# A change to a kernel

A Trainium2 kernel in Tile. Each change is traced through the code before it is run; then its result is given, and at the end why.

## The reference

~~~python
import numpy as np
def setup_inputs():
    batch, heads, seq, dim = 8, 12, 512, 64
    return {
        "Q": np.random.randn(batch, heads, seq, dim).astype(np.float32),
        "K": np.random.randn(batch, heads, seq, dim).astype(np.float32),
        "V": np.random.randn(batch, heads, seq, dim).astype(np.float32),
    }
def reference(Q: np.ndarray, K: np.ndarray, V: np.ndarray) -> np.ndarray:
    Q_feat = np.maximum(0, Q)
    K_feat = np.maximum(0, K)
    KV = np.einsum('bhkd,bhkv->bhdv', K_feat, V)
    K_sum = np.sum(K_feat, axis=2)
    numerator = np.einsum('bhqd,bhdv->bhqv', Q_feat, KV)
    denominator = np.einsum('bhqd,bhd->bhq', Q_feat, K_sum)
    return (numerator / (denominator[:, :, :, None] + 1e-10)).astype(np.float32)
import numpy as _np_drawn
_drawn = setup_inputs
def setup_inputs():
    _np_drawn.random.seed(103631162)
    return _drawn()
~~~

## The kernel

This version passes the check below.

~~~python
from concourse import mybir
import concourse.bass as bass
import concourse.tile as tile
def kernel_body(
    tc: tile.TileContext,
    Q: bass.AP,
    K: bass.AP,
    V: bass.AP,
    out: bass.AP,
):
    nc = tc.nc
    B, H, S, D = Q.shape
    assert D == 64
    P = 128
    D1, D4 = D + 1, D + 4
    R = S * 4 // P
    RQ = 2 * R
    U = RQ // 2
    NO = B * H // 8
    assert NO * 8 == B * H and R == 16
    RING = 6
    NOUT = 11
    RUNS = (1,) * 11
    fp32 = mybir.dt.float32
    bf16 = mybir.dt.bfloat16
    Act = mybir.ActivationFunctionType
    Alu = mybir.AluOpType
    PE, PL, VE, AC, SP = nc.tensor, nc.gpsimd, nc.vector, nc.scalar, nc.sync
    def view(X):
        return X.rearrange("b h s d -> (b h s d)").rearrange("(n p f) -> n p f", p=P, f=RQ * D)
    Qr, Kr, Vr, Or = view(Q), view(K), view(V), view(out)
    def sb(name, shape, dt):
        return nc.alloc_sbuf_tensor(name, shape, dt)[:]
    handles = []
    def sems(*names):
        new = [nc.alloc_semaphore(n) for n in names]
        handles.extend(new)
        return new
    ident = sb("ident", [P, P], bf16)
    ident32 = sb("ident32", [P, P], fp32)
    mask_k = sb("mask_k", [P, 2], fp32)
    mask_v = sb("mask_v", [P, 2], fp32)
    mask_h = sb("mask_h", [P, 8, 2], fp32)
    k_all = sb("k_all", [P, RING, RQ, D], bf16)
    v_all = sb("v_all", [P, RING, RQ, D], bf16)
    q_all = sb("q_all", [P, RING + 1, U * P], bf16)
    o_all = sb("o_all", [P, NOUT, RQ, D], fp32)
    o_sb = [o_all[:, i] for i in range(NOUT)]
    k8, v8 = o_sb[0], o_sb[1]
    q_sb = sb("q_sb", [P, U, P], bf16)
    qt_sb = sb("qt_sb", [P, U, P], bf16)
    kf = [sb(f"kf{i}", [P, R, 2, D], bf16) for i in range(2)]
    vo_all = sb("vo", [P, 2, R, 2, D4], bf16)
    vo = [vo_all[:, i] for i in range(2)]
    kvd = sb("kvd", [P, 8, 2 * D1], bf16)
    ot = sb("ot", [P, U, 8, 16], fp32)
    own = sb("own", [P, U, 8, 2], fp32)
    den = sb("den", [P, RQ], fp32)
    rec = [sb(f"rec{i}", [P, RQ], fp32) for i in range(2)]
    ps_kv = nc.alloc_psum_tensor("ps_kv", [P, 2, 512], fp32)[:]
    ps_q = [nc.alloc_psum_tensor(f"ps_q{i}", [P, 512], fp32)[:] for i in range(2)]
    ps_o = [nc.alloc_psum_tensor(f"ps_o{i}", [P, 1024], fp32)[:] for i in range(2)]
    ps_den = ps_q[1][:, 0:256].rearrange("p (u h c) -> p u h c", u=U, h=8)
    ALL, LAST = sems("all", "last")
    GONE, = sems("gone")
    ID, STG, PR0, PR1, DEN, NRM0, NRM1, DV = sems(
        "id", "stg", "pr0", "pr1", "den", "nrm0", "nrm1", "dv")
    VC, KVD, OT = sems("vc", "kvd", "ot")
    CQ0, CQ1, CK0, CK1, CB0, CB1, CD, CO0, CO1 = sems(
        "cq0", "cq1", "ck0", "ck1", "cb0", "cb1", "cd", "co0", "co1")
    landed = {}
    stored = sems("st0") * 2 + [ALL] * (NO - 4) + [LAST] * 2
    def land(name):
        landed[name], = sems(name)
        return landed[name]
    PE.addr_align(256, offset=0, max_nops=0)
    for eng, to, X, c in ((SP, k8, Kr, "k0"), (AC, v8, Vr, "v0")):
        d = eng.dma_start(out=to.rearrange("p r d -> p (r d)"), in_=X[0]).then_inc(land(c), 16)
        tc.no_tile_sem_insts.add(d.ins.name)
    tc.close()
    tc.compile()
    PL.addr_align(128, offset=112, max_nops=0)
    VE.addr_align(128, offset=120, max_nops=0)
    PL.dma_start(out=q_all[:, RING], in_=Qr[0], single_packet=True).then_inc(land("q0"), 16)
    run_of = {0: 0}
    def slot(o):
        return (o - 1) % RING if o > 0 else RING
    def load(o, n):
        last, to = o + n - 1 - RING, slot(o)
        for X, tile_, c, freed in ((Kr, k_all, "k", PR1), (Vr, v_all, "v", VC), (Qr, q_all, "q", None)):
            if last > 0 and freed:
                PL.wait_ge(freed, last + 1)
            t = tile_ if c == "q" else tile_.rearrange("p n r d -> p n (r d)")
            PL.dma_start(out=t[:, to:to + n], in_=X[o:o + n].rearrange("n p f -> p n f"),
                         single_packet=True).then_inc(land(f"{c}{o}"), 16)
        for i in range(o, o + n):
            run_of[i] = o
    def buf(o):
        return (o + 1) % NOUT
    def store(eng, o):
        eng.wait_ge(NRM1, o + 2)
        eng.dma_start(out=Or[o], in_=o_sb[buf(o)].rearrange("p r d -> p (r d)")).then_inc(stored[o], 16)
    def store_pair(o):
        PL.wait_ge(NRM1, o + 3)
        PL.dma_start(out=Or[o:o + 2].rearrange("n p f -> p n f"),
                     in_=o_all[:, buf(o):buf(o) + 2].rearrange("p n r d -> p n (r d)"),
                     single_packet=True).then_inc(stored[o], 16)
    PL.memset(ident, 0.0).then_inc(ID, 1)
    PL.wait_ge(ID, 1)
    PL.affine_select(out=ident, in_=ident, compare_op=Alu.not_equal, fill=1.0, base=0,
                     pattern=[[-1, P]], channel_multiplier=1).then_inc(ID, 1)
    o = 1
    for n in RUNS:
        load(o, n)
        o += n
    assert o == NO
    for i in range(0, NO - 2, 2):
        store_pair(i)
    PL.sem_inc(GONE, 1)
    for i in range(NO - 2, NO):
        store(SP, i)
    seen = set()
    def arrived(eng, c, o):
        s = landed[f"{c}{run_of[o]}"]
        if (eng.engine, s.num) not in seen:
            seen.add((eng.engine, s.num))
            eng.wait_ge(s, 16)
    def back(j):
        for v in range(8):
            t = PE.transpose(ps_o[j][:, P * v:P * v + P], ot[:, 8 * j + v].rearrange("p h c -> p (h c)"), ident32)
        t.then_inc((CB0, CB1)[j], 1)
    def into(i):
        PE.wait_ge(STG, i)
        for j in range(2):
            if j:
                PE.wait_ge(DEN, i)
            dst = ps_q[j].bitcast(bf16).rearrange("p (u f) -> p u f", u=U // 2)
            for u in range(U // 2):
                if j and u == U // 2 - 1:
                    PE.wait_ge(VC, i)
                t = PE.transpose(dst[:, u], q_sb[:, j * (U // 2) + u], ident)
            t.then_inc((CQ0, CQ1)[j], 1)
        for g in range(2):
            PE.wait_ge((PR0, PR1)[g], i)
            for r in range(R):
                for half in range(2):
                    rows = slice(64 * half, 64 * half + 64)
                    t = PE.matmul(ps_kv[:, half, 0:2 * (D + 2)].rearrange("p (t d) -> p t d", t=2),
                                  kf[g][rows, r].rearrange("p s d -> p (s d)"), vo[g][rows, r, :, 1:D4 - 1],
                                  start=(g == 0 and r == 0), stop=(g == 1 and r == R - 1), skip_group_check=True)
            t.then_inc((CK0, CK1)[g], 1)
    def turn(i):
        with PE.If(i < NO + 1):
            into(i)
        PE.wait_ge(OT, i)
        back(0)
        back(1)
        PE.wait_ge(KVD, i)
        for u in range(U):
            t = PE.matmul(ps_den[:, u], qt_sb[:, u], kvd[:, :, 0:2 * D1:2 * D1 - 1],
                          start=True, stop=True, skip_group_check=True)
        t.then_inc(CD, 1)
        q = qt_sb.rearrange("p u (h c) -> p u h c", h=8)
        for j in range(2):
            PE.wait_ge((NRM0, NRM1)[j], i)
            ps = ps_o[j].rearrange("p (h u c) -> p h u c", h=4, u=U)
            for h in range(4):
                t = PE.matmul(ps[:, h], kvd[:, 4 * j + h, 1:2 * D + 1], q[:, :, 4 * j + h, :],
                              start=True, stop=True, skip_group_check=True)
            t.then_inc((CO0, CO1)[j], 1)
    with PE.Fori(1, NO + 2) as i:
        turn(i)
    def v_rows(o, g):
        rows = slice(R * g, R * g + R)
        return v_all[:, slot(o), rows] if o > 0 else v8[:, rows]
    def k_rows(o, g):
        rows = slice(R * g, R * g + R)
        return k_all[:, slot(o), rows] if o > 0 else k8[:, rows]
    def v_scalar(o):
        arrived(AC, "v", o)
        if o == 0:
            AC.wait_ge(ID, 5)
        AC.activation(vo[0][:, :, 1, 2:D + 2], v_rows(o, 0), Act.Copy, scale=mask_v[:, 1:2]).then_inc(VC, 1)
    v_scalar(0)
    for o in range(NO):
        for j in range(2):
            AC.wait_ge((CQ0, CQ1)[j], o + 1)
            AC.activation(qt_sb[:, j * (U // 2):(j + 1) * (U // 2)],
                          ps_q[j].bitcast(bf16).rearrange("p (u f) -> p u f", u=U // 2), Act.Relu)
        AC.wait_ge(CK1, o + 1)
        for s in range(2):
            for c in range(2):
                t = AC.copy(
                    kvd[64 * c:64 * c + 64, s::2, c * D1:c * D1 + D1].rearrange("p (g t) d -> p g t d", t=2),
                    ps_kv[64 * s:64 * s + 64, :, 0:2 * (D + 2)].rearrange(
                        "p g (t d) -> p g t d", t=2)[:, :, :, c:c + D1])
        t.then_inc(KVD, 1)
        if o + 1 < NO:
            v_scalar(o + 1)
        for j in range(2):
            AC.wait_ge((CO0, CO1)[j], o + 1)
            t = AC.copy(ot[:, :, 4 * j:4 * j + 4],
                        ps_o[j].rearrange("p (h u c) -> p u h c", h=4, u=U))
        t.then_inc(OT, 1)
    AC.wait_ge(KVD, NO)
    AC.wait_ge(DEN, NO + 1)
    AC.sem_inc(KVD, 1)
    def prep(o, g):
        arrived(VE, "k", o)
        for s in range(2):
            VE.tensor_scalar(kf[g][:, :, s, :], k_rows(o, g), scalar1=0.0,
                             scalar2=mask_k[:, s:s + 1], op0=Alu.max, op1=Alu.mult)
        arrived(VE, "v", o)
        for t in range(1 + g):
            if t and o:
                VE.wait_ge(DV, 2 * o + DV0)
            x = VE.tensor_scalar(vo[g][:, :, t, 2:D + 2], v_rows(o, g), scalar1=mask_v[:, t:t + 1],
                                 scalar2=None, op0=Alu.mult)
        x.then_inc((PR0, PR1)[g], 1)
    def stage(o):
        arrived(VE, "q", o)
        VE.tensor_copy(q_sb.rearrange("p u f -> p (u f)"), q_all[:, slot(o)]).then_inc(STG, 1)
    def norm(o):
        dst = o_sb[buf(o)]
        if o >= NOUT:
            VE.wait_ge(stored[o - NOUT], 16)
        if o == NO - 1:
            VE.wait_ge(DV, 2 * o + 2 + DV0)
        if o == 0:
            VE.wait_ge(VC, 1)
        for j in range(2):
            rs = slice(R * j, R * j + R)
            VE.wait_ge((CB0, CB1)[j], o + 2)
            VE.tensor_tensor(dst[:, rs], ps_o[j].rearrange("p (r d) -> p r d", d=D),
                             rec[o % 2][:, rs].unsqueeze(2).to_broadcast([P, R, D]),
                             op=Alu.mult).then_inc((NRM0, NRM1)[j], 1)
    def denominators(o):
        VE.wait_ge(CD, o + 1)
        VE.scalar_tensor_tensor(
            own.rearrange("p u h c -> p u (h c)"), ps_den.rearrange("p u h c -> p u (h c)"), 1e-10,
            mask_h.rearrange("p h c -> p (h c)").unsqueeze(1).to_broadcast([P, U, 16]),
            op0=Alu.add, op1=Alu.mult).then_inc(DEN, 1)
        VE.wait_ge(DEN, o + 2)
        VE.tensor_reduce(out=den.rearrange("p (u c) -> p u c", c=2), in_=own.rearrange("p u h c -> p u c h"),
                         op=Alu.add, axis=mybir.AxisListType.X).then_inc(DV, 1)
        VE.wait_ge(DV, 2 * o + 1 + DV0)
        VE.reciprocal(rec[o % 2], den).then_inc(DV, 1)
    VE.memset(kvd.rearrange("p h d -> p (h d)").bitcast(fp32), 0.0).then_inc(DEN, 1)
    VE.memset(ot.rearrange("p u h c -> p (u h c)"), 0.0).then_inc(OT, 1)
    VE.wait_ge(ID, 2)
    VE.tensor_copy(ident32, ident).then_inc(ID, 1)
    VE.wait_ge(ID, 3)
    VE.tensor_reduce(out=mask_v, in_=ident32.rearrange("p (a t b) -> p t a b", a=2, t=2),
                     op=Alu.add, axis=mybir.AxisListType.XY).then_inc(ID, 1)
    VE.tensor_reduce(out=mask_k, in_=ident32.rearrange("p (t s b) -> p s t b", t=4, s=2),
                     op=Alu.add, axis=mybir.AxisListType.XY).then_inc(NRM0, 1)
    VE.tensor_reduce(out=mask_h, in_=ident32.rearrange("p (h b) -> p h b", h=8).unsqueeze(2).to_broadcast([P, 8, 2, 16]),
                     op=Alu.add, axis=mybir.AxisListType.X).then_inc(NRM1, 1)
    VE.wait_ge(ID, 4)
    VE.tensor_copy(vo_all.rearrange("p g r t d -> p (g r) t d")[:, :, :, 1:D4 - 1][:, :, :, 0:D + 2:D1],
                   mask_v.unsqueeze(1).unsqueeze(3).to_broadcast([P, 2 * R, 2, 2])).then_inc(ID, 1)
    DV0 = 0
    VE.wait_ge(ID, 5)
    prep(0, 0)
    prep(0, 1)
    stage(0)
    for o in range(NO):
        if o + 1 < NO:
            VE.wait_ge(CK0, o + 1)
            prep(o + 1, 0)
            stage(o + 1)
        if o > 0:
            norm(o - 1)
        denominators(o)
        if o + 1 < NO:
            prep(o + 1, 1)
    norm(NO - 1)
    SP.wait_ge(CO1, NO + 1)
    SP.wait_ge(GONE, 1)
    used = sorted(s.num for s in handles if s.num not in (ALL.num, LAST.num))
    assert used == list(range(used[0], used[-1] + 1))
    SP.sem_clear(range(used[0], used[-1] + 1))
    SP.wait_ge(ALL, 16 * (NO - 4) // 2)
    SP.wait_ge(LAST, 32)
    SP.sem_clear(range(ALL.num, LAST.num + 1))
_INS = ['Q', 'K', 'V']
_OUTS = [((8, 12, 512, 64), 'float32')]
def kernel(**inputs):
    import numpy as _np
    import concourse.bacc as _bacc
    import concourse.tile as _tile
    from concourse import mybir as _mybir
    from concourse.bass_utils import run_bass_kernel_spmd as _run
    nc = _bacc.Bacc("TRN2", target_bir_lowering=False, num_devices=1)
    arrays, args = {}, []
    for name in _INS:
        a = _np.ascontiguousarray(inputs[name])
        if a.dtype.kind in "iu":
            a = a.astype(_np.int64)
        arrays[f"in_{name}_dram"] = a
        args.append(nc.dram_tensor(f"in_{name}_dram", a.shape, _mybir.dt.from_np(a.dtype), kind="ExternalInput").ap())
    for i, (shape, dtype) in enumerate(_OUTS):
        dt = _mybir.dt.from_np(_np.dtype(dtype))
        args.append(nc.dram_tensor(f"out_{i}_dram", shape, dt, kind="ExternalOutput").ap())
    with _tile.TileContext(nc) as tc:
        kernel_body(tc, *args)
    r = _run(nc, [arrays], core_ids=[0])
    got = tuple(r.results[0][f"out_{i}_dram"] for i in range(len(_OUTS)))
    return got[0]
~~~

## The check

Each version is built for the chip and then run in the instruction-level simulator with its race detector on. The run must end, and the outputs must be finite and agree with the reference within bounds. A version can fail by a data race, a semaphore race, a deadlock, NaN or inf, wrong values, a read of memory that it has not written, or a refusal by the build. The simulator fills memory that was never written with NaN and refuses most reads of bytes that still belong to an earlier tile. Tile gives a tile its slot at its first write; tiles of one tag take their slots in the order in which the code first writes them, while other ready work may be reordered; a deadlock over slots is found when the kernel is built. The race detector takes semaphore waits and drains, with what follows from them, as order. Queue order serves between TensorE's matmuls and transposes, except in the row-tile case below; on another engine it does not order a compute instruction's write after an earlier compute instruction's read, whatever the distance. It also counts as data races, when nothing orders them, two engines on one PSUM bank and 32-partition quadrant, reads included; two matmuls from different row tiles of one tiling mode into one bank and quadrant; and two Pool instructions in which different Q7 cores both read or both write the same 16 partitions, the cores being counted from each operand's start partition. A wait on an engine's compute instruction covers its earlier compute instructions. Most reads of SBUF or PSUM bytes last written under another tensor's name are refused, padding included.

## Change 1, to the kernel above

~~~diff
--- before.py
+++ after.py
@@ -98,10 +98,10 @@
     def buf(o):
         return (o + 1) % NOUT
     def store(eng, o):
-        eng.wait_ge(NRM1, o + 2)
+        eng.wait_ge(NRM1, o + 3)
         eng.dma_start(out=Or[o], in_=o_sb[buf(o)].rearrange("p r d -> p (r d)")).then_inc(stored[o], 16)
     def store_pair(o):
-        PL.wait_ge(NRM1, o + 3)
+        PL.wait_ge(NRM1, o + 4)
         PL.dma_start(out=Or[o:o + 2].rearrange("n p f -> p n f"),
                      in_=o_all[:, buf(o):buf(o) + 2].rearrange("p n r d -> p n (r d)"),
                      single_packet=True).then_inc(stored[o], 16)
@@ -150,11 +150,6 @@
                                   start=(g == 0 and r == 0), stop=(g == 1 and r == R - 1), skip_group_check=True)
             t.then_inc((CK0, CK1)[g], 1)
     def turn(i):
-        with PE.If(i < NO + 1):
-            into(i)
-        PE.wait_ge(OT, i)
-        back(0)
-        back(1)
         PE.wait_ge(KVD, i)
         for u in range(U):
             t = PE.matmul(ps_den[:, u], qt_sb[:, u], kvd[:, :, 0:2 * D1:2 * D1 - 1],
@@ -168,6 +163,11 @@
                 t = PE.matmul(ps[:, h], kvd[:, 4 * j + h, 1:2 * D + 1], q[:, :, 4 * j + h, :],
                               start=True, stop=True, skip_group_check=True)
             t.then_inc((CO0, CO1)[j], 1)
+        with PE.If(i < NO + 1):
+            into(i)
+        PE.wait_ge(OT, i)
+        back(0)
+        back(1)
     with PE.Fori(1, NO + 2) as i:
         turn(i)
     def v_rows(o, g):
@@ -179,7 +179,7 @@
     def v_scalar(o):
         arrived(AC, "v", o)
         if o == 0:
-            AC.wait_ge(ID, 5)
+            AC.wait_ge(ID, 4)
         AC.activation(vo[0][:, :, 1, 2:D + 2], v_rows(o, 0), Act.Copy, scale=mask_v[:, 1:2]).then_inc(VC, 1)
     v_scalar(0)
     for o in range(NO):
@@ -198,13 +198,10 @@
         if o + 1 < NO:
             v_scalar(o + 1)
         for j in range(2):
-            AC.wait_ge((CO0, CO1)[j], o + 1)
+            AC.wait_ge((CO0, CO1)[j], o + 2)
             t = AC.copy(ot[:, :, 4 * j:4 * j + 4],
                         ps_o[j].rearrange("p (h u c) -> p u h c", h=4, u=U))
         t.then_inc(OT, 1)
-    AC.wait_ge(KVD, NO)
-    AC.wait_ge(DEN, NO + 1)
-    AC.sem_inc(KVD, 1)
     def prep(o, g):
         arrived(VE, "k", o)
         for s in range(2):
@@ -235,7 +232,7 @@
                              rec[o % 2][:, rs].unsqueeze(2).to_broadcast([P, R, D]),
                              op=Alu.mult).then_inc((NRM0, NRM1)[j], 1)
     def denominators(o):
-        VE.wait_ge(CD, o + 1)
+        VE.wait_ge(CD, o + 2)
         VE.scalar_tensor_tensor(
             own.rearrange("p u h c -> p u (h c)"), ps_den.rearrange("p u h c -> p u (h c)"), 1e-10,
             mask_h.rearrange("p h c -> p (h c)").unsqueeze(1).to_broadcast([P, U, 16]),
@@ -245,22 +242,23 @@
                          op=Alu.add, axis=mybir.AxisListType.X).then_inc(DV, 1)
         VE.wait_ge(DV, 2 * o + 1 + DV0)
         VE.reciprocal(rec[o % 2], den).then_inc(DV, 1)
-    VE.memset(kvd.rearrange("p h d -> p (h d)").bitcast(fp32), 0.0).then_inc(DEN, 1)
+    VE.memset(qt_sb.rearrange("p u f -> p (u f)").bitcast(fp32), 0.0)
+    VE.memset(kvd.rearrange("p h d -> p (h d)").bitcast(fp32), 0.0).then_inc(KVD, 1)
     VE.memset(ot.rearrange("p u h c -> p (u h c)"), 0.0).then_inc(OT, 1)
     VE.wait_ge(ID, 2)
-    VE.tensor_copy(ident32, ident).then_inc(ID, 1)
-    VE.wait_ge(ID, 3)
+    VE.tensor_copy(ident32, ident).then_inc(DEN, 1)
+    VE.wait_ge(DEN, 1)
     VE.tensor_reduce(out=mask_v, in_=ident32.rearrange("p (a t b) -> p t a b", a=2, t=2),
                      op=Alu.add, axis=mybir.AxisListType.XY).then_inc(ID, 1)
     VE.tensor_reduce(out=mask_k, in_=ident32.rearrange("p (t s b) -> p s t b", t=4, s=2),
-                     op=Alu.add, axis=mybir.AxisListType.XY).then_inc(NRM0, 1)
+                     op=Alu.add, axis=mybir.AxisListType.XY).then_inc(NRM0, 2)
     VE.tensor_reduce(out=mask_h, in_=ident32.rearrange("p (h b) -> p h b", h=8).unsqueeze(2).to_broadcast([P, 8, 2, 16]),
-                     op=Alu.add, axis=mybir.AxisListType.X).then_inc(NRM1, 1)
-    VE.wait_ge(ID, 4)
+                     op=Alu.add, axis=mybir.AxisListType.X).then_inc(NRM1, 2)
+    VE.wait_ge(ID, 3)
     VE.tensor_copy(vo_all.rearrange("p g r t d -> p (g r) t d")[:, :, :, 1:D4 - 1][:, :, :, 0:D + 2:D1],
                    mask_v.unsqueeze(1).unsqueeze(3).to_broadcast([P, 2 * R, 2, 2])).then_inc(ID, 1)
     DV0 = 0
-    VE.wait_ge(ID, 5)
+    VE.wait_ge(ID, 4)
     prep(0, 0)
     prep(0, 1)
     stage(0)
@@ -275,7 +273,6 @@
         if o + 1 < NO:
             prep(o + 1, 1)
     norm(NO - 1)
-    SP.wait_ge(CO1, NO + 1)
     SP.wait_ge(GONE, 1)
     used = sorted(s.num for s in handles if s.num not in (ALL.num, LAST.num))
     assert used == list(range(used[0], used[-1] + 1))
~~~

### Trace

1. Hunks in order.
- `store` and `store_pair` raise their `NRM1` thresholds by 1.
- `turn` moves `into(i)` and both `back` calls behind the `ps_den` and `ps_o` matmuls.
- `v_scalar(0)` waits `ID` 4 instead of 5.
- ScalarE waits `CO0/CO1` at o+2; its closing `KVD` and `DEN` waits and `sem_inc(KVD)` go.
- `denominators` waits `CD` at o+2.
- Setup adds a memset of `qt_sb`; the `kvd` memset increments `KVD`, the `ident32` copy increments `DEN`; `mask_k` and `mask_h` increment `NRM0`/`NRM1` by 2; `ID` counts drop by 1.
- SP loses `wait_ge(CO1, NO + 1)`.

2. Constants: NO = 96/8 = 12, R = 16, U = 16. `PE.Fori(1, NO + 2)` runs i = 1..13. Turn i now does denominators and products for o = i-2, `into` for o = i-1, and `back` for o = i-2. Turn 1 works on dummies; turn 13 skips `into`.

3. Does turn 1 read unwritten bytes? It waits `KVD` ≥ 1, given by the VectorE memset of `kvd`. The `qt_sb` memset is earlier on the same engine, so the wait covers it. Both views cover whole tensors: 8·130 = 1040 and 16·128 = 2048 bf16, both even. The dummy matmuls write zeros to `ps_den` and `ps_o`. `back` reads `ot`, zeroed under `OT` ≥ 1, and `ident32`. The latter is written after the `kvd` memset, so `KVD` does not cover it; `PE.wait_ge((NRM0, NRM1)[j], i)` does, since `mask_k` and `mask_h` follow the copy.

4. Turn 1 continued: `into(1)` needs `STG` 1, `DEN` 1 (the `ident32` copy), `VC` 1, `PR0` 1, `PR1` 1, all supplied by setup, `prep(0, ·)`, `stage(0)` and `v_scalar(0)`. `back` brings `CB0/CB1` to 1. ScalarE then fills `qt_sb` after `CQ` and `kvd` after `CK1`, taking `KVD` to 2. Could those writes race the dummy reads or the memsets? `CQ0` comes from a TensorE instruction after the dummy matmuls and after the `KVD` wait, so both are ordered.

5. Turn 2: `KVD` ≥ 2; denominators of o = 0, `CD` = 2; `NRM` ≥ 2 is met by the initial jump to 2; `CO` = 2. VectorE has finished `prep(1,0)` and `stage(1)` after `CK0` ≥ 1, and `denominators(0)` now passes `CD` ≥ 2 and makes `DEN` 2. `into(2)` waits `DEN` ≥ 2 before overwriting `ps_q[1]`, which holds `ps_den`. `VC` 2 comes from `v_scalar(1)`, issued before the `CO` wait, and `PR1` 2 from `prep(1,1)` after `denominators(0)`. ScalarE copies `ot` at `CO` ≥ 2, `OT` = 2, `back` runs, `CB` = 2, `norm(0)` passes and makes `NRM` 3. No cycle here.

6. Middle, VectorE loop o: `norm(o-1)` waits `CB` ≥ o+1, from turn o+1. That turn needs `DEN` o+1 from `denominators(o-1)`, `PR1` o+1 from `prep(o,1)` and `OT` o+1 from ScalarE step o-1; all precede. `denominators(o)` needs turn o+2's head, thus `KVD` o+2 from ScalarE step o, which needs `CK1` ≥ o+1. ScalarE then needs `CO` o+2, behind `NRM` o+2, which `norm(o-1)` has just given.

7. Last: turn 13 waits `KVD` 13 = 1 + 12, `NRM` 13 from `norm(10)`, and `OT` 13 from ScalarE's twelfth step. `norm(11)` waits `CB` ≥ 13. Everything terminates.

8. PSUM reuse. Turn i writes `ps_den` in the bank of `ps_q[1]`; ScalarE's read of that bank for o = i-2 precedes its `KVD` increment to i. VectorE's read for o = i-3 is closed by `DEN` ≥ i-1 in the preceding `into`. `ps_kv` is restarted after the same `KVD` ≥ i. `ps_o` products of turn i wait `NRM` ≥ i, which is `norm(i-3)`; `back` overwrites them only after `OT` ≥ i, after both ScalarE copies. The Trainium skill's bank-and-quadrant rule is kept.

9. SBUF reuse. `kf[1]` and `vo[1]` are rewritten by `prep(o+1,1)` after `CD` ≥ o+2, issued later than the matmuls of `into(o+1)`. ScalarE's part of `vo[0]` waits `CK1` ≥ o+1. `ot` is rewritten after `CO` from turn o+2, past the transposes of turn o+1. `rec[o % 2]` is rewritten after `norm(o-2)`: turn o+1 waited `NRM` ≥ o+1, and `CD` o+2 follows it. The read of `rec` in `norm(o-1)` is covered by `DV` ≥ 2o in `prep(o,1)`. `own` and `den` are covered by that wait too.

10. Setup reads: `VE.wait_ge(DEN, 1)` orders `ident32` before the reductions. `ID` runs 1, 2 (GpSimd), 3 (`mask_v`), 4 (`vo` borders). `ID` ≥ 4 covers `mask_k` and `mask_h`, earlier on VectorE, and `mask_v` for ScalarE.

11. Semaphores with two sources. `KVD`: ScalarE's first increment follows `CQ0`, after TensorE passed `KVD` ≥ 1. `OT`: ScalarE's first follows `CO` ≥ 2, after turn 1's `OT` wait. No wait can be met by the wrong engine.

12. Stores: `norm(o)` leaves `NRM1` = o+3, so `store` is right, and `store_pair(o)` at o+4 covers `norm(o+1)`. `norm(11)` reuses buffer 1 after `st0` ≥ 16, given by pair 0.

13. Is the clear still ordered without the `CO1` wait? SP's last store waits `NRM1` ≥ 14, the final increment, by `norm(11)`. That follows `CB1` 13, TensorE's last increment, which follows `OT` 13, ScalarE's last. GpSimd's waits end before `GONE`. Each cleared semaphore's last increment is behind one of these; `DEN` 13 is awaited by VectorE itself. The removed ScalarE tail existed only to feed turn 13's `KVD`, now fed by the memset.

14. Is `.then_inc(NRM0, 2)` legal on VectorE? The Trainium skill's overview says compute semaphores increment by 1, which casts doubt on it. No printed line shows a builder refusing 2, and the count's arithmetic is consistent. This doubt stays open.

15. Weighing: order, counts, banks and final clear all close. The riskiest new access is the denominator matmul into the bank of `ps_q[1]` at the head of a turn, closed by `PE.wait_ge(KVD, i)` together with `DEN` in the previous `into`. The remaining risk is a build refusal of the increment by 2. The forecast is a pass.

Verdict before the run: it passes the check (chance of passing: 80 in 100).

### Result

The version passed the check. It also gave the right result on a Trainium2 chip.

## Why change 1 passed

A near version read memory that it had not written, or went out of bounds:

~~~text
RuntimeError: Attempt to read data for sbuf tensor qt_sb (id: 16) accessed memory that's uninitialized
~~~

From that version to this one:

~~~diff
--- before.py
+++ after.py
@@ -243,4 +243,5 @@
         VE.wait_ge(DV, 2 * o + 1 + DV0)
         VE.reciprocal(rec[o % 2], den).then_inc(DV, 1)
+    VE.memset(qt_sb.rearrange("p u f -> p (u f)").bitcast(fp32), 0.0)
     VE.memset(kvd.rearrange("p h d -> p (h d)").bitcast(fp32), 0.0).then_inc(KVD, 1)
     VE.memset(ot.rearrange("p u h c -> p (u h c)"), 0.0).then_inc(OT, 1)
~~~

The rotated `turn` makes its first trip run the `ps_den` and `ps_o` matmuls before any `into`. Both read `qt_sb`, which ScalarE first fills only after `CQ0` reaches 1, later in that same trip. The added `VE.memset(qt_sb...)` supplies those bytes. It covers the whole tensor (16·128 = 2048 bf16) and precedes, on VectorE, the `kvd` memset with `.then_inc(KVD, 1)`. `PE.wait_ge(KVD, i)` at i = 1 therefore covers it, by the check's rule that a wait on an engine's compute instruction covers its earlier compute instructions.

The near version differs by that one line. It stopped with `sbuf tensor qt_sb ... uninitialized`; the message names no instruction, but the first `ps_den` matmul is the likely reader. The deciding rule, that a plain matmul may not read unwritten bytes, comes from the check and the message. Zeros in `kvd` do not excuse the read. In the kernel before the change, `into` and a `KVD` increment issued after ScalarE's `qt_sb` writes came before these matmuls.

The dummy results go unused: `denominators(0)` waits `CD` 2, ScalarE waits `CO` 2, and `back` overwrites `ps_o`. The near version on a chip: not run; by the code, stray bytes there would likely not reach the output.

The trace in hindsight. Step 3 decided it: it asked whether turn 1 reads unwritten bytes and closed that with the `qt_sb` memset under `KVD` ≥ 1. Turn 13 does meet `KVD` 13 = 1 + 12, `NRM` 13 = 2 + 11 and `OT` 13 = 1 + 12; the last store's `NRM1` 14 = 2 + 12 also holds.

Step 15 named the `ps_den` bank as riskiest, whereas the near version broke on the operand of those same matmuls. Step 14's open doubt is settled: the build accepted `.then_inc(NRM0, 2)` and the chip run was right, although the Trainium skill's overview says compute semaphores increment by 1.

To carry over. When a loop is rotated so that consumers run before producers on the first trip, list every operand of that dummy trip and find, for each, an initial write that a wait ahead of its first read covers.
